# A change to a kernel

A Trainium2 kernel in Tile. Each change is traced through the code before it is run; then its result is given, and at the end why.

## The inputs

From the reference program:

~~~python
D_MODEL = 1024
BATCH = 1
SEQ = 256
DEPTH = 2
N_A_LAYERS = DEPTH // 2
N_B_LAYERS = DEPTH - N_A_LAYERS
A_CHUNK = 128
A_GROUPS = 8
A_WIDTH = 2 * D_MODEL
A_GROUP_DIM = A_WIDTH // A_GROUPS
B_HEADS = 16
B_HEAD_DIM = D_MODEL // B_HEADS
B_BLOCK = 256
B_TOPK = 3
B_QCHUNK = 32
N_EXPERTS = 64
TOP_K = 8
N_GROUPS = 8
TOPK_GROUPS = 4
EXPERT_DIM = 256
SHARED_DIM = 256
ROUTED_SCALE = 2.5
MOE_ROW_BLOCK = 128
RMS_EPS = 1e-6
LN_EPS = 1e-5
NEG_INF = -1e30
kernel_name = 'hybrid_gmlp_moba_moe_yoco'
_drawn_inputs = setup_inputs
def setup_inputs(seed: int = 0) -> dict:
    key = jax.random.key(seed)
    ks = jax.random.split(key, 32)
    f32 = jnp.float32
    def nrm(k, shape, s):
        return jax.random.normal(k, shape, f32) * s
    D = D_MODEL
    return {
        'x': nrm(ks[0], (BATCH, SEQ, D), 1.0),
        'c': nrm(ks[1], (BATCH, D), 1.0),
        'ada_w': nrm(ks[2], (DEPTH, D, 6 * D), 0.2 * D ** -0.5),
        'ada_b': nrm(ks[3], (DEPTH, 6 * D), 0.02),
        'norm_mix': 1.0 + nrm(ks[4], (DEPTH, D), 0.02),
        'norm_ffn': 1.0 + nrm(ks[5], (DEPTH, D), 0.02),
        'a_w_in': nrm(ks[6], (N_A_LAYERS, D, 2 * A_WIDTH), D ** -0.5),
        'a_b_in': nrm(ks[7], (N_A_LAYERS, 2 * A_WIDTH), 0.02),
        'a_ln_g': 1.0 + nrm(ks[8], (N_A_LAYERS, A_WIDTH), 0.02),
        'a_ln_b': nrm(ks[9], (N_A_LAYERS, A_WIDTH), 0.02),
        'a_w_s': nrm(ks[10], (N_A_LAYERS, A_GROUPS, A_CHUNK, A_CHUNK), 0.5 * A_CHUNK ** -0.5),
        'a_b_s': 1.0 + nrm(ks[11], (N_A_LAYERS, A_GROUPS, A_CHUNK), 0.02),
        'a_w_out': nrm(ks[12], (N_A_LAYERS, A_WIDTH, D), A_WIDTH ** -0.5),
        'kv_norm': 1.0 + nrm(ks[13], (D,), 0.02),
        'kv_ada_w': nrm(ks[14], (D, 2 * D), 0.2 * D ** -0.5),
        'kv_ada_b': nrm(ks[15], (2 * D,), 0.02),
        'kv_w_k': nrm(ks[16], (D, D), D ** -0.5),
        'kv_w_v': nrm(ks[17], (D, D), D ** -0.5),
        'b_w_q': nrm(ks[18], (N_B_LAYERS, D, D), D ** -0.5),
        'b_w_o': nrm(ks[19], (N_B_LAYERS, D, D), D ** -0.5),
        'moe_router': nrm(ks[20], (DEPTH, D, N_EXPERTS), D ** -0.5),
        'moe_bias': nrm(ks[21], (DEPTH, N_EXPERTS), 0.01),
        'moe_w_gate': nrm(ks[22], (DEPTH, N_EXPERTS, D, EXPERT_DIM), D ** -0.5),
        'moe_w_up': nrm(ks[23], (DEPTH, N_EXPERTS, D, EXPERT_DIM), D ** -0.5),
        'moe_w_down': nrm(ks[24], (DEPTH, N_EXPERTS, EXPERT_DIM, D), EXPERT_DIM ** -0.5),
        'sh_w_gate': nrm(ks[25], (DEPTH, D, SHARED_DIM), D ** -0.5),
        'sh_w_up': nrm(ks[26], (DEPTH, D, SHARED_DIM), D ** -0.5),
        'sh_w_down': nrm(ks[27], (DEPTH, SHARED_DIM, D), SHARED_DIM ** -0.5),
        'final_norm': 1.0 + nrm(ks[28], (D,), 0.02),
    }
def setup_inputs(seed=0):
    import zlib
    import numpy as np
    out = dict(_drawn_inputs(seed))
    spreads = {}
    factors = {'norm_mix': 8.0,
     'norm_ffn': 3.374,
     'a_b_in': 8.0,
     'a_ln_g': 8.0,
     'a_ln_b': 8.0,
     'a_b_s': 8.0,
     'kv_norm': 8.0,
     'kv_ada_w': 3.145,
     'kv_ada_b': 8.0,
     'final_norm': 2.739}
    for name, (base, spread) in spreads.items():
        noise = np.random.default_rng([zlib.crc32(name.encode()), seed]).standard_normal(out[name].shape)
        drawn = base * np.exp(spread * noise) if base else spread * noise
        out[name] = __import__('jax').numpy.asarray(drawn.astype(out[name].dtype))
    for name, factor in factors.items():
        out[name] = (out[name] * factor).astype(out[name].dtype)
    return out
~~~

## The kernel

This version passes the check below. Parts that the changes do not touch are left out, as marked.

~~~python
from contextlib import ExitStack, nullcontext
import concourse.bass as bass
import concourse.tile as tile
from concourse import mybir
from concourse.bass import ds
from concourse._compat import with_exitstack
F32 = mybir.dt.float32
F32R = mybir.dt.float32r
BF16 = mybir.dt.bfloat16
I32 = mybir.dt.int32
AF = mybir.ActivationFunctionType
ALU = mybir.AluOpType
AX = mybir.AxisListType
P = 128
D = 1024
KT = 8
NE = 64
NJ = 96
RMS_EPS = 1e-6
LN_EPS = 1e-5
STATIC = (3, 3)
NPRE = 3
SDOWN = 2
LAG = 3.0
def _plan(s0):
    caps = [96] * s0
    n = NE - s0
    dyn = [160, 128, 128, 128] + [96] * 7 + [64] * 18
    dyn += [32] * (n - len(dyn))
    caps += dyn[:n]
    odd = [k for k in range(s0, NE) if caps[k] % 64]
    items = [[k] for k in range(s0, NE) if caps[k] % 64 == 0]
    first = [list(range(a, min(a + 2, s0))) for a in range(0, s0, 2)]
    for p in first:
        if len(p) == 1 and caps[p[0]] % 64:
            p.append(odd.pop())
    while odd:
        items.append([odd.pop(0)] + ([odd.pop()] if odd else []))
    cost = lambda p: sum(caps[k] for k in p) / 64 * 0.9 - len(p)
    items.sort(key=cost)
    last, items = items[:1], items[1:]
    seq = [k for p in first for k in p]
    lag = LAG + sum(cost(p) for p in first)
    while items:
        p = items.pop(-1 if lag <= 1.0 else 0)
        lag = max(0.0, lag + cost(p))
        seq += p
    seq += last[0]
    units = []
    blocks = []
    pend = None
    for k in seq:
        c = caps[k]
        base = 0
        while c - base >= 64:
            blocks.append([(k, base, 64)])
            base += 64
        if c - base:
            if pend is None:
                pend = (k, base, 32)
            else:
                blocks.append([pend, (k, base, 32)])
                pend = None
    if pend is not None:
        blocks.append([pend, None])
    for blk in blocks:
        if len(blk) == 1:
            k, base, _ = blk[0]
            units += [(k, base), (k, base + 32)]
        else:
            for s in blk:
                units.append((s[0], s[1]) if s else (NE + 1, 0))
    while len(units) % 8:
        units.append((NE + 1, 0))
    return caps, seq, blocks, units
PLANS = [_plan(s) for s in STATIC]
SAME = [STATIC.index(s) for s in STATIC]
NUS = [len(p[3]) for p in PLANS]
_TAB = {}
# ... lines 80 to 82 left out
    at = 0
    def add(name, a):
        nonlocal at
        a = np.broadcast_to(np.asarray(a, np.float32), (P, np.shape(a)[-1]))
        _TAB[name] = (at, a.shape[1])
        at += a.shape[1]
        cols.append(a)
# ... lines 90 to 109 left out
_TABV = _tab()
NTAB = _TABV.shape[1]
PK = {"c": (0, 8), "bu": (8, 16), "lng": (24, 16), "nmix0": (40, 8), "nffn0": (48, 8),
      "nmix1": (56, 8), "nffn1": (64, 8), "kvn": (72, 8),
      "adab0": (80, 32), "adab1": (112, 32), "kvab": (144, 16)}
NPK = 160
@with_exitstack
def tile_model(ctx: ExitStack, tc: tile.TileContext, A: dict, out: bass.AP):
    nc = tc.nc
    V, S, G, T = nc.vector, nc.scalar, nc.gpsimd, nc.tensor
    cst = ctx.enter_context(tc.tile_pool(name="cst", bufs=1))
    wp = ctx.enter_context(tc.tile_pool(name="wp", bufs=1))
    big = ctx.enter_context(tc.tile_pool(name="big", bufs=5))
    sb = ctx.enter_context(tc.tile_pool(name="sb", bufs=1))
    ps = ctx.enter_context(tc.tile_pool(name="ps", bufs=4, space=bass.MemoryType.PSUM))
    uid = [0]
    def nm(s):
        uid[0] += 1
        return f"{s}_{uid[0]}"
    def b8(shape=(P, KT, 256), dt=F32):
        return big.tile(list(shape), dt, tag="b8", name=nm("b8"))
    def s2(shape, dt=F32):
        return sb.tile(list(shape), dt, tag="s2", name=nm("s2"), bufs=6)
    def h1(shape, dt=F32):
        return sb.tile(list(shape), dt, tag="h1", name=nm("h1"), bufs=5)
    def sm(shape, dt=F32, tag="sm", bufs=5):
        return sb.tile(list(shape), dt, tag=tag, name=nm(tag), bufs=bufs)
    def g4(shape, dt=F32):
        return sb.tile(list(shape), dt, tag="g4", name=nm("g4"), bufs=2)
    def wk(shape=(P, 512), dt=F32):
        return ps.tile(list(shape), dt, tag="wk", name=nm("wk"), bufs=4)
    def accs():
        return [ps.tile([P, 512], F32, tag="acc", name=nm("acc"), bufs=4) for _ in range(4)]
    issued = []
    def after(back=1):
        return tc.issue_after(issued[-back]) if len(issued) >= back else nullcontext()
    def load_w(src, n=6144, xa=None, xb=None):
        wa = wb = None
        with after():
            if n >= 4096:
                wa = (xa or wp).tile([P, 4096], F32, tag="wa", name=nm("wa"), bufs=2 if xa else 3)
                ins = nc.sync.dma_start(wa, src[:, 0:4096])
            if n % 4096:
                wb = (xb or wp).tile([P, 2048], F32, tag="wb", name=nm("wb"), bufs=1 if xb else 3)
                ins = nc.sync.dma_start(wb, src[:, n - 2048:n])
        issued.append(ins.ins)
        return wa, wb
    def load_cols(src, i, n, k=KT):
        wa, wb = load_w(src[:, i * 6144:i * 6144 + n], n)
        if wa is not None:
            wa = wa.rearrange("p (k n) -> p k n", k=k)
        if wb is not None:
            wb = wb.rearrange("p (k n) -> p k n", k=k if k == KT else 2)
        return wa, wb
    nsplit = [0]
    def halves(src, pool, eng=None):
        a, b = src.shape[1], src.shape[2]
        t = pool.tile([P, 2, a, b], F32R, tag="scr", name=nm("scr"), bufs=4)
        S.copy(t[:, 0], src)
        nsplit[0] += 1
        (eng or (G if nsplit[0] % 4 == 0 else V)).tensor_tensor(t[:, 1], src, t[:, 0], ALU.subtract)
        return t
    def mm3(out, lhs, rhs, start, stop):
        T.matmul(out, lhs[0], rhs[0], start=start, stop=False, skip_group_check=True)
        T.matmul(out, lhs[0], rhs[1], start=False, stop=False, skip_group_check=True)
        T.matmul(out, lhs[1], rhs[0], start=False, stop=stop, skip_group_check=True)
    pk = cst.tile([P, NPK], F32, name="pk")
    nc.sync.dma_start(pk, A["pk"])
    xt = cst.tile([P, 2, D], F32, name="xt")
    tab = cst.tile([P, NTAB], F32, name="tab")
    def tb(name, rows=P):
        a, n = _TAB[name]
        return tab[0:rows, a:a + n]
    def pkc(name):
        a, n = PK[name]
        return pk[:, a:a + n]
    onesf = cst.tile([P, P], F32, name="onesf")
    G.memset(onesf, 1.0)
    ident = cst.tile([P, P], F32, name="ident")
    G.affine_select(ident, onesf, [[-1, P]], ALU.is_equal, 0.0, base=0, channel_multiplier=1)
    identb = cst.tile([P, P], BF16, name="identb")
    V.tensor_copy(identb, ident)
    onesb = cst.tile([P, P], BF16, name="onesb")
    G.memset(onesb, 1.0)
    c64b = cst.tile([P, NE], BF16, name="c64b")
    G.memset(c64b, 64.0)
    tri = cst.tile([P, P], BF16, name="tri")
    G.affine_select(tri, onesb, [[1, P]], ALU.is_ge, 0.0, base=0, channel_multiplier=-1)
    tris = cst.tile([NE, NE], BF16, name="tris")
    G.affine_select(tris, onesb[0:NE, 0:NE], [[1, NE]], ALU.is_gt, 0.0, base=0, channel_multiplier=-1)
    mhalf = cst.tile([P, 2], F32, name="mhalf")
    G.memset(mhalf, -0.5)
    pidxb = cst.tile([NE, 1], BF16, name="pidxb")
    G.iota(pidxb, [[0, 1]], base=0, channel_multiplier=1, allow_small_or_imprecise_dtypes=True)
    cs = cst.tile([P, KT], F32, name="cs")
    S.activation(cs, pkc("c"), AF.Silu)
    def ada_block(wsrc, biasT, i, dstT, nt=3, gate=None, quiet=False):
        wa, wb = load_w(wsrc, 6144 if nt == 3 else 4096)
        wav = wa.rearrange("p (k n) -> p k n", k=KT)
        sa = s2((P, 512))
        if not quiet:
            V.tensor_scalar(wav[:, 0, :], wav[:, 0, :], cs[:, 0:1], None, ALU.mult)
            for k in range(1, KT):
                V.scalar_tensor_tensor(sa if k == KT - 1 else wav[:, 0, :], wav[:, k, :], cs[:, k:k + 1],
                                       wav[:, 0, :], ALU.mult, ALU.add)
        sb_ = None
        sums = [(wav, sa)] if quiet else []
        if wb is not None:
            sb_ = h1((P, 256))
            sums.append((wb.rearrange("p (k n) -> p k n", k=KT), sb_))
        for w, o in sums:
            for k in range(KT):
# ... lines 222 to 225 left out
        def part(c, n):
            return sa[:, c:c + n] if c < 512 else sb_[:, c - 512:c - 512 + n]
        def finish():
            n = 2 * min([nt] + list(gate or {}))
# ... lines 230 to 236 left out
            for j, (r, dst) in (gate or {}).items():
                pg = wk((P, 256))
                T.matmul(pg, onesf, part(j * 256, 256), start=True, stop=False)
                T.matmul(pg, ident[0:16, r:r + 1].to_broadcast([16, P]), gb, start=False, stop=True)
                S.copy(dst, pg)
        return finish
    gb = cst.tile([16, 256], F32, name="gb")
    adaT = [cst.tile([P, 32], F32, name=f"adaT{l}") for l in range(2)]
    kvT = cst.tile([P, 16], F32, name="kvT")
    g1 = [None, None]
    g2 = [None, None]
    def ada(l, i, quiet=False):
        gate = {}
        for j in range(3):
            n = 3 * i + j - 16
            if n == 0:
                g1[l] = g4((P, D))
            if n == 4:
                g2[l] = g4((P, D))
            if n >= 0:
                gate[j] = (8 * l + n, (g1 if n < 4 else g2)[l][:, 256 * (n % 4):256 * (n % 4) + 256])
        return ada_block(A["wada"][l, i], pkc(f"adab{l}"), i, adaT[l], 3, gate, quiet)
    def kvada(i, quiet=False):
        n = 768 if i < 2 else 512
        return ada_block(A["wkva"][:, i * 6144:i * 6144 + n * 8], pkc("kvab"), i, kvT, n // 256, None, quiet)
    def scale_of(sc, norm, name):
        a = cst.tile([P, KT], F32, name=name)
        V.scalar_tensor_tensor(a, sc, 1.0, norm, ALU.add, ALU.mult)
        return a
    def pieces(x):
        return [x[:, q // 2, 512 * (q % 2):512 * (q % 2) + 512] for q in range(4)]
    def rstd_of(xs, junk):
        ms = sm([P, 2], tag="t1", bufs=8)
        ss = sm([P, 2], tag="t1", bufs=8)
        st = sm([P, 2, 6], tag="st", bufs=1)
        for q in range(2):
            V.bn_stats(st[:, q, :], xs[q])
            S.activation(pieces(junk)[2 + q], xs[2 + q], AF.Square, accum_out=ss[:, q:q + 1])
        mv = sm([P, 2], tag="t1", bufs=8)
        V.bn_aggr(mv, st)
        V.scalar_tensor_tensor(ms[:, 0:1], mv[:, 0:1], mv[:, 0:1], mv[:, 1:2], ALU.mult, ALU.add)
        V.scalar_tensor_tensor(ms[:, 1:2], ss[:, 0:1], 1.0, ss[:, 1:2], ALU.mult, ALU.add)
# ... lines 279 to 283 left out
    def normed(xs):
        rt = b8((P, 2, D))
        r = rstd_of(xs, rt)
        ro = pieces(rt)
        for q in (0, 2, 1, 3):
            if q < 2:
                V.tensor_scalar(ro[q], xs[q], r[:, 0:1], None, ALU.mult)
            else:
                S.activation(ro[q], xs[q], AF.Copy, scale=r[:, 1:2])
        return rt, r
    def keep(xs):
        for q, o in enumerate(pieces(xt)):
            (V.tensor_copy if q % 2 else S.copy)(o, xs[q])
    def transposed(rt, tags=("wk",) * 4):
        o = []
        for c2 in range(KT // 2):
            pt = ps.tile([P, 2, 256], F32, tag=tags[c2], name=nm(tags[c2]), bufs=4)
            for cc in range(2):
                for tt in range(2):
                    c = 2 * c2 + cc
                    T.transpose(pt[:, cc, tt * P:(tt + 1) * P], rt[:, tt, c * P:(c + 1) * P], ident)
                o.append(pt[:, cc, :])
        return o
    def feature_major(rt, a, b):
        o = b8()
        for c, pt in enumerate(transposed(rt)):
            if c % 2 == 0:
                V.tensor_scalar(o[:, c, :], pt, a[:, c:c + 1], b[:, c:c + 1], ALU.mult, ALU.add)
            else:
                S.activation(o[:, c, :], pt, AF.Identity, bias=b[:, c:c + 1], scale=a[:, c:c + 1])
        return o
    def feature_major_halves(rt, mods, outs, tags=("wk",) * 4):
        pts = transposed(rt, tags)
        for (hi, lo), (a, b) in zip(outs, mods):
            for c, pt in enumerate(pts):
                S.activation(hi[:, c, :], pt, AF.Identity, bias=b[:, c:c + 1], scale=a[:, c:c + 1])
                t = h1((P, 256))
                V.scalar_tensor_tensor(t, pt, a[:, c:c + 1], hi[:, c, :], ALU.mult, ALU.subtract)
                V.tensor_scalar(lo[:, c, :], t, b[:, c:c + 1], None, ALU.add)
    def project_T(w, src, ep, pool):
        for q in range(w.shape[2] // P):
            h = halves(w[:, :, q * P:(q + 1) * P], pool)
            pu = wk((P, 256))
            for k in range(KT):
                mm3(pu, [h[:, 0, k, :], h[:, 1, k, :]], [src[0][:, k, :], src[1][:, k, :]], k == 0, k == KT - 1)
            ep(q, pu)
    def project(w, src, ep, pool, banks=None):
        for q in range(w.shape[2] // 256):
            pv = [wk((P, 256)) for _ in range(2)]
            for kh in range(2):
                h = halves(w[:, 4 * kh:4 * kh + 4, q * 256:(q + 1) * 256], pool)
                for tt in range(2):
                    for k in range(4):
                        kk = 4 * kh + k
                        c = slice(tt * P, (tt + 1) * P)
                        mm3(pv[tt], [src[0][:, kk, c], src[1][:, kk, c]], [h[:, 0, k, :], h[:, 1, k, :]], kk == 0, kk == KT - 1)
            for tt in range(2):
                ep(q, tt, pv[tt])
    def residual(x, acc, g):
        tmp = []
        for q in range(4):
            tmp.append(s2((P, 512)))
            hs = slice(512 * (q % 2), 512 * (q % 2) + 512)
            V.tensor_tensor(tmp[q], acc[q], g[:, hs], ALU.mult)
        for q, eng in enumerate((V, V, V, V)):
            xs = x[:, q // 2, 512 * (q % 2):512 * (q % 2) + 512]
            eng.tensor_tensor(xs, xs, tmp[q], ALU.add)
    def moe(l, own, xs, inps, quiet):
        def om(shape, dt=F32, tag="sm", bufs=5):
            return own.tile(list(shape), dt, tag=tag, name=nm(tag), bufs=bufs)
        caps, seq, blocks, units = PLANS[l]
        NU = len(units)
# ... lines 356 to 365 left out
        for tt in range(2):
# ... lines 367 to 370 left out
        for tt in range(2):
            for hf in range(2):
                S.activation(rh[:, tt, 512 * hf:512 * hf + 512], xs[2 * tt + hf], AF.Copy, scale=r[:, tt:tt + 1])
            V.tensor_tensor(rl[:, tt, :], rt[:, tt, :], rh[:, tt, :], ALU.subtract)
        if inps:
# ... lines 376 to 382 left out
        for tt in range(2):
# ... lines 384 to 390 left out
        for tt in range(2):
            V.max(gm[:, tt, :], gs[:, tt, :])
        V.memset(gm[:, :, 4:8], -3.0e38)
        for tt in range(2):
# ... lines 395 to 401 left out
        for tt in range(2):
            V.max(t8[:, tt, :], cm[:, tt, :])
        for tt in range(2):
# ... lines 405 to 408 left out
        T.matmul(pc[:, 0, :], tri, sel[:, 0, :], start=True, stop=True)
        T.matmul(pc[:, 1, :], tri, sel[:, 1, :], start=True, stop=False)
        T.matmul(pc[:, 1, :], onesb, sel[:, 0, :], start=False, stop=True)
        pn = wk((NE, NE + 2))
        for tt in range(2):
            T.matmul(pn[:, 0:NE], c64b, sel[:, tt, :], start=(tt == 0), stop=(tt == 1))
        for tt in range(2):
            T.matmul(pn[:, NE:NE + 1], sel[:, tt, :], c64b[:, 0:1], start=(tt == 0), stop=(tt == 1))
        slot = om([P, 2, NE], BF16, tag="slot", bufs=1)
# ... lines 418 to 430 left out
        T.matmul(po, pidxb, pr, start=True, stop=True)
# ... lines 432 to 434 left out
        for tt in range(2):
# ... lines 436 to 443 left out
        for tt in range(2):
# ... lines 445 to 449 left out
        for tt in range(2):
# ... lines 451 to 454 left out
        for tt in range(2):
            V.tensor_scalar(wsel[:, tt, :], wsel[:, tt, :], wrec[:, tt:tt + 1], 2.5, ALU.mult, ALU.mult)
        pgt = wk((NE, 256))
        for tt in range(2):
            T.transpose(pgt[:, tt * P:(tt + 1) * P], wsel[:, tt, :], ident)
        GT = om([NE, 256], tag="GT", bufs=1)
        S.copy(GT, pgt)
        pgu = wk((P, 2, NU))
        for tt in range(2):
# ... lines 464 to 482 left out
        ints = om([1, NJ + 1], I32, tag="ints", bufs=1)
        V.tensor_copy(ints[:, NJ:NJ + 1], ost[0:1, 1:2])
        tj = om([NE, NJ])
        V.tensor_scalar(tj, tb("iota", NE)[:, 0:NJ], ost[:, 0:1], None, ALU.subtract)
        inb = om([NE, NJ])
        V.tensor_scalar(inb, tj, 0.0, None, ALU.is_ge)
        ohj = om([NE, NJ], tag="ohj", bufs=1)
        V.scalar_tensor_tensor(ohj, tj, ovf, inb, ALU.is_lt, ALU.mult)
        bmj = om([NE, NJ], tag="bmj", bufs=1)
        V.tensor_scalar(tj, tj, 64.0, capc, ALU.mult, ALU.add)
        V.tensor_tensor(bmj, tj, ohj, ALU.mult)
        pe = wk((1, NJ))
        ohjb = om([NE, NJ], BF16, tag="ohjb", bufs=1)
        V.tensor_copy(ohjb, ohj)
        T.matmul(pe, pidxb, ohjb, start=True, stop=True)
        V.tensor_copy(ints[:, 0:NJ], pe)
        ends = [f() for f in quiet[:NPRE]]
        swa, swb = load_w(A["wsh"][l], 6144, None if l else own, None if l else own)
        swa = swa.rearrange("p (k n) -> p k n", k=KT)
        ends += [f() for f in quiet[NPRE:]]
        weights = {}
        gate = g2[l]
        def gated(wb):
            w = wb.rearrange("p (k n) -> p k n", k=2)
            G.tensor_tensor(w, w, gate.unsqueeze(1).to_broadcast([P, 2, D]), ALU.mult)
            return w
        def get_w(k):
            while k not in weights:
                kk = seq[len(weights)]
                if kk < STATIC[l]:
                    src = A["wexp"][l * NE + kk]
                else:
                    with after(3):
                        e = nc.sync.value_load(order[0:1, kk:kk + 1], min_val=0, max_val=NE - 1)
                    src = A["wexp"][ds(e + l * NE, 1)].rearrange("o p n -> p (o n)")
                n = len(weights)
                wa, wb = load_w(src, 6144, own if n % 5 in (2, 4) else None, own if n % 4 == 3 else None)
                weights[kk] = (wa.rearrange("p (k n) -> p k n", k=KT), gated(wb))
            return weights[k]
        acc = []
        def begin():
            acc.extend(accs())
            for q, x in enumerate(pieces(xt)):
                T.matmul(acc[q], ident, x, start=True, stop=True, skip_group_check=True)
        def shared_down():
            for k in range(2):
                for tt in range(2):
                    for hf in range(2):
                        T.matmul(acc[2 * tt + hf], hid[:, k, tt * P:(tt + 1) * P], swb[:, k, hf * 512:(hf + 1) * 512],
                                 start=False, stop=True, skip_group_check=True)
        groups = {}
        def prep(g):
            u0 = 8 * g
            oh = om([P, 2, 256], F32R, tag="oh", bufs=1)
            V.tensor_tensor(oh.rearrange("p t (u i) -> p t u i", i=32),
                            slotU[:, :, u0:u0 + 8].unsqueeze(3).to_broadcast([P, 2, 8, 32]),
                            tb("iota")[:, 1:33].unsqueeze(1).unsqueeze(1).to_broadcast([P, 2, 8, 32]), ALU.is_equal)
            pu = om([NE, 8, 32], BF16, tag="pu", bufs=2)
            V.tensor_scalar(pu, tb(f"rk{SAME[l]}", NE)[:, u0:u0 + 8].unsqueeze(2).to_broadcast([NE, 8, 32]),
                            rank, None, ALU.is_equal)
            pw = wk((P, 2, 8))
            for q in range(2):
                for tt in range(2):
                    T.matmul(pw[:, q, :], oh[:, tt, q * P:(q + 1) * P],
                             gu[:, tt, u0 + 4 * q:u0 + 4 * q + 4, :].rearrange("p u i -> p (u i)"),
                             start=(tt == 0), stop=(tt == 1))
            wm = om([P, 2, 8], tag="t2", bufs=6)
            V.tensor_tensor(wm, pw, tb("wmask").unsqueeze(1).to_broadcast([P, 2, 8]), ALU.mult)
            wr = om([P, 2], tag="t1", bufs=8)
            V.tensor_reduce(wr, wm, AX.X, ALU.add)
            ws = om([P, 2, 2], tag="ws", bufs=3)
            V.tensor_copy(ws[64:128, :, 0], wr[0:64, :])
            V.tensor_copy(ws[64:128, :, 1], wr[64:128, :])
            groups[g] = (oh, pu, ws, b8())
        def gather(g, c):
            oh, pu, ws, hg = groups[g]
            pg = wk((P, 2, 256))
            for cc in range(2):
                d = 2 * c + cc
                n = 0
                for tt in range(2):
                    for half in (rh, rl):
                        T.matmul(pg[:, cc, :], half[:, tt, d * P:(d + 1) * P], oh[:, tt, :], start=(n == 0), stop=(n == 3))
                        n += 1
            V.tensor_scalar(hg[:, 2 * c, :], pg[:, 0, :], sc2[:, 2 * c:2 * c + 1], sh2[:, 2 * c:2 * c + 1], ALU.mult, ALU.add)
            S.activation(hg[:, 2 * c + 1, :], pg[:, 1, :], AF.Identity, bias=sh2[:, 2 * c + 1:2 * c + 2],
                         scale=sc2[:, 2 * c + 1:2 * c + 2])
        def gate_up(hsrc, segs):
            pg = wk((P, 256))
            for k in range(KT):
                for q in range(2):
                    for a, n, w in segs:
                        T.matmul(pg[64 * q + a:64 * q + a + n, :], hsrc(k, a, a + n), w[0][:, k, q * 256:(q + 1) * 256],
                                 start=(k == 0), stop=(k == KT - 1))
            return pg
        def act(pg, wcol):
            hd = h1((P, 256))
            S.activation(hd[64:128, :], pg[0:64, :], AF.Silu)
            V.scalar_tensor_tensor(hd[64:128, :], pg[64:128, :], wcol, hd[64:128, :], ALU.mult, ALU.mult)
            return hd
        def flip(hd):
            pt = wk((P, 2, 64))
            for k in range(2):
                T.transpose(pt[:, k, :], hd[64:128, k * P:(k + 1) * P], ident[64:128, 64:128])
            ht = om([P, 2, 64], tag="ht", bufs=2)
            S.copy(ht, pt)
            return ht
        def down(ht, segs):
            py = wk()
            for k in range(2):
                for q in range(2):
                    for a, n, w in segs:
                        T.matmul(py[64 * q + a:64 * q + a + n, :], ht[:, k, a:a + n], w[1][:, k, q * 512:(q + 1) * 512],
                                 start=(k == 0), stop=(k == 1))
            t0 = s2((P, 512), F32R)
            S.copy(t0[0:64, :], py[0:64, :])
            V.tensor_tensor(t0[64:128, :], py[0:64, :], t0[0:64, :], ALU.subtract)
            t1 = s2((P, 512), F32R)
            S.copy(t1[64:128, :], py[64:128, :])
            V.tensor_tensor(t1[0:64, :], py[64:128, :], t1[64:128, :], ALU.subtract)
            return t0, t1
        def place(pu, idx):
            pp = wk((P, 256))
            for q in range(2):
                T.matmul(pp[64 * q:64 * q + 64, :], pu, slotT, start=True, stop=True)
            st = h1((P, 256), F32R)
            V.tensor_scalar(st, pp, idx, None, ALU.is_equal)
            return st
        def scatter(st, t01):
            for tt in range(2):
                for hf in range(2):
                    T.matmul(acc[2 * tt + hf], st[:, tt * P:(tt + 1) * P], t01[hf], start=False, stop=True,
                             skip_group_check=True)
        def segs_of(b):
            blk = blocks[b]
            if len(blk) == 1:
                return [(0, 64, get_w(blk[0][0]))]
            if blk[1] is None:
                return [(0, 64, get_w(blk[0][0]))]
            return [(0, 32, get_w(blk[0][0])), (32, 32, get_w(blk[1][0]))]
        ng = NU // 8
        prep(0)
        for c in range(4):
            gather(0, c)
        hid = g4((P, 2, 256))
        for f in range(2):
            pg = ps.tile([P, 2, 256], F32, tag="acc", name=nm("acc"), bufs=4)
            for q in range(2):
                for k in range(KT):
                    T.matmul(pg[:, q, :], swa[:, k, q * 256 + f * P:q * 256 + (f + 1) * P], hT[:, k, :],
                             start=(k == 0), stop=(k == KT - 1))
            sg = h1((P, 256))
            S.activation(sg, pg[:, 0, :], AF.Silu)
            V.tensor_tensor(hid[:, f, :], pg[:, 1, :], sg, ALU.mult)
        for f in ends:
            f()
        swb = gated(swb)
        def run(b0, b1):
            st_ht, st_y, st_s = {}, {}, {}
            segs = {}
            for b in range(b0, b1 + 2):
                if b < b1:
                    g, j = divmod(b, 4)
                    if j == 0 and g + 1 < ng:
                        prep(g + 1)
                    segs[b] = segs_of(b)
                    hg = groups[g][3]
                    pg = gate_up(lambda k, a0, a1: hg[:, k, j * 64 + a0:j * 64 + a1], segs[b])
                    hd = act(pg, groups[g][2][64:128, j // 2, j % 2:j % 2 + 1])
                if b0 <= b - 1 < b1:
                    st_y[b - 1] = down(st_ht.pop(b - 1), segs[b - 1])
                if b < b1:
                    st_ht[b] = flip(hd)
                    i0, _ = _TAB[f"idx{SAME[l]}"]
                    st_s[b] = place(groups[g][1][:, 2 * j:2 * j + 2, :].rearrange("e u i -> e (u i)"),
                                    tab[:, i0 + b:i0 + b + 1])
                if b0 <= b - 2 < b1:
                    scatter(st_s.pop(b - 2), st_y.pop(b - 2))
                if b < b1 and g + 1 < ng:
                    gather(g + 1, j)
                if b == 1:
                    begin()
                if b == SDOWN:
                    shared_down()
        nov = nc.values_load(ints[0:1, NJ:NJ + 1], min_val=0, max_val=NJ)
        run(0, nblk)
        issued.clear()
        with tc.If(nov > 0):
            with tc.For_i(0, nov, 1) as iv:
                e = nc.sync.value_load(ints[0:1, ds(iv, 1)], min_val=0, max_val=NE - 1)
                wa, wb = load_w(A["wexp"][ds(e + l * NE, 1)].rearrange("o p n -> p (o n)"), 6144, own, own)
                w = (wa.rearrange("p (k n) -> p k n", k=KT), gated(wb))
                oc = om([NE, 2], tag="t1", bufs=8)
                V.tensor_copy(oc[:, 0:1], ohj[:, ds(iv, 1)])
                V.tensor_copy(oc[:, 1:2], bmj[:, ds(iv, 1)])
                ob = om([NE, NE], BF16, tag="ob", bufs=1)
                V.tensor_copy(ob, oc[:, 0:1].to_broadcast([NE, NE]))
                bb = om([NE, P], BF16, tag="bb", bufs=1)
                V.tensor_copy(bb, oc[:, 1:2].to_broadcast([NE, P]))
                pq = wk((P, 8))
                for tt in range(2):
                    T.matmul(pq[:, tt:tt + 1], slotT[:, tt * P:(tt + 1) * P], ob[:, 0:1], start=True, stop=True)
                    T.matmul(pq[:, 2 + tt:3 + tt], GT[:, tt * P:(tt + 1) * P], oc[:, 0:1], start=True, stop=True)
                T.matmul(pq[:, 4:5], bb, onesb[0:NE, 0:1], start=True, stop=True)
                q5 = om([P, 8], tag="q5", bufs=1)
                V.tensor_copy(q5[:, 0:5], pq[:, 0:5])
                V.tensor_scalar(q5[:, 0:2], q5[:, 0:2], q5[:, 4:5], None, ALU.subtract)
                gr2 = om([P, 2, 2], F32R, tag="gr2", bufs=1)
                V.tensor_copy(gr2[:, :, 0], q5[:, 2:4])
                V.tensor_tensor(gr2[:, :, 1], q5[:, 2:4], gr2[:, :, 0], ALU.subtract)
                oh = s2((P, 2, 2, 64), F32R)
                for tt in range(2):
                    V.tensor_scalar(oh[:, tt], tb("iota")[:, 1:65].unsqueeze(1).to_broadcast([P, 2, 64]), q5[:, tt:tt + 1],
                                    None, ALU.is_equal)
                pw = wk((P, 2))
                for tt in range(2):
                    T.matmul(pw, oh[:, tt].rearrange("p r i -> p (r i)"), gr2[:, tt, :], start=(tt == 0), stop=(tt == 1))
                wc = om([P, 1], tag="t1", bufs=8)
                V.tensor_reduce(wc, pw, AX.X, ALU.add)
                hg = s2((P, KT, 64))
                for d in range(KT):
# ... lines 704 to 710 left out
                sg = [(0, 64, w)]
                pg = gate_up(lambda k, a0, a1: hg[:, k, a0:a1], sg)
                y = down(flip(act(pg, wc[64:128, :])), sg)
                ic = om([P, 1], tag="t1", bufs=8)
                V.tensor_tensor(ic, tb("half"), q5[:, 4:5], ALU.add)
                scatter(place(ob, ic), y)
        issued.clear()
        return acc
    def phase(name):
        return tc.tile_pool(name=name, bufs=1, reuse_waits="tile")
    later = [lambda i=i: ada(0, i) for i in range(3, 8)]
    later += [lambda: kvada(0)]
    begun = []
    def fill(n=1):
        for f in begun:
            f()
        begun[:] = [f() for f in later[:n]]
        del later[:n]
    with phase("pb") as pool:
        ends = [ada(0, 0)]
        nc.sync.dma_start(xt, A["x"].rearrange("(a p) d -> p a d", p=P))
        ends += [ada(0, 1), ada(0, 2)]
        nc.sync.dma_start(gb, A["gb"])
        for f in ends:
            f()
        wT = pool.tile([P, 8, P], F32, tag="wT", name="wT")
# ... lines 737 to 740 left out
        hT = [pool.tile([P, KT, 256], F32R, tag="hh", name=nm("hh"), bufs=2) for _ in range(2)]
# ... lines 742 to 758 left out
        def u_out(c, pu):
            S.activation(uT[c // 8][:, c % 8, :], pu, AF.Gelu_apprx_tanh, bias=pkc("bu")[:, c:c + 1])
        c = 0
        for i in range(3):
            for w in load_cols(A["win"], i, 6144 if i < 2 else 4096):
                if w is not None:
                    project_T(w, hT, lambda q, pu: u_out(c + q, pu), pool)
                    c += w.shape[2] // P
            fill()
            if i == 0:
                nc.sync.dma_start(tab, A["tab"])
        c = 0
        for i in range(3):
            for w in load_cols(A["win"][:, 16384:], i, 6144 if i < 2 else 4096):
                if w is None:
                    continue
# ... lines 775 to 777 left out
                def v_out(q, tt, pv):
                    dst = v[tt][:, c + q * 256:c + q * 256 + 256]
                    V.tensor_tensor(dst, pv, bv[:, q * 256:q * 256 + 256], ALU.add)
                    S.activation(dst, dst, AF.Gelu_apprx_tanh)
                project(w, hT, v_out, pool)
                c += n
            fill()
        for tt in range(2):
            st = pool.tile([P, 4, 6], F32, tag="bn", name=nm("bn"), bufs=2)
            for q in range(4):
                V.bn_stats(st[:, q, :], v[tt][:, q * 512:(q + 1) * 512])
            mv = sm([P, 2], tag="t1", bufs=8)
            V.bn_aggr(mv, st)
            rs = sm([P, 1], tag="t1", bufs=8)
            V.tensor_scalar(rs, mv[:, 1:2], LN_EPS, None, ALU.add)
            rs2 = sm([P, 1], tag="t1", bufs=8)
            G.tensor_tensor(rs2, rs, mhalf[:, 0:1], ALU.pow)
            V.tensor_scalar(v[tt], v[tt], mv[:, 0:1], rs2, ALU.subtract, ALU.mult)
        acc = accs()
        dc = 0
        for i in range(3):
            wa, wb = load_cols(A["wout"], i, 6144 if i < 2 else 4096, 4)
            for q in range(6 if wb is not None else 4):
                w = wa[:, q:q + 1, :] if q < 4 else wb[:, q - 4:q - 3, :]
                pp = wk((P, 2, P))
                for tt in range(2):
                    T.matmul(pp[:, tt, :], v[tt][:, dc * P:(dc + 1) * P], wT[:, dc // 2, :], start=True, stop=True)
                u = uT[dc // 8][:, dc % 8, :]
                sv = h1((P, 2, P))
                V.scalar_tensor_tensor(sv, pp, pkc("lng")[:, dc:dc + 1], t2[:, dc:dc + 1, :].to_broadcast([P, 2, P]),
                                       ALU.mult, ALU.add)
                V.tensor_tensor(u, u, sv.rearrange("p a b -> p (a b)"), ALU.mult)
                y = s2((P, 2, 256), F32R)
                S.copy(y[:, 0, :], u)
                V.tensor_tensor(y[:, 1, :], u, y[:, 0, :], ALU.subtract)
                h = halves(w, pool)
                for tt in range(2):
                    for hf in range(2):
                        cs_ = slice(tt * P, (tt + 1) * P)
                        ns_ = slice(hf * 512, (hf + 1) * 512)
                        mm3(acc[2 * tt + hf], [y[:, 0, cs_], y[:, 1, cs_]], [h[:, 0, 0, ns_], h[:, 1, 0, ns_]],
                            dc == 0, dc == 15)
                dc += 1
            fill()
        fill(0)
        residual(xt, acc, g1[0])
    def qkvo(i):
        return load_cols(A["wqkvo"], i, 6144 if i < 5 else 2048)
    with phase("pm0") as own:
        acc = moe(0, own, pieces(xt), False, [lambda i=i: kvada(i, True) for i in (1, 2)] + [lambda i=i: ada(1, i, True) for i in range(3)])
    got = [qkvo(i) for i in range(3)]
    with phase("pe") as pool:
        later += [lambda i=i: ada(1, i) for i in range(3, 7)]
        scm = scale_of(adaT[1][:, 8:16], pkc("nmix1"), "scm1")
        sck = scale_of(kvT[:, 8:16], pkc("kvn"), "sck")
        rt, _ = normed(acc)
        hk = [b8(dt=F32R) for _ in range(2)]
        hq = [pool.tile([P, KT, 256], F32R, tag="hh", name=nm("hh"), bufs=2) for _ in range(2)]
        keep(acc)
        feature_major_halves(rt, [(sck, kvT[:, 0:8]), (scm, adaT[1][:, 0:8])], [hk, hq], ("wk", "wk", "acc", "acc"))
        msk = sm([P, P], tag="msk", bufs=1)
        G.memset(msk, 0.0)
        G.affine_select(msk, msk, [[-1, P]], ALU.is_ge, -1.0e30, base=0, channel_multiplier=1)
        kT = b8()
        vt = b8((P, 2, D))
        def k_out(c, pu):
            S.copy(kT[:, c, :], pu)
        def v_out(c, tt, pv):
            (V.tensor_copy if tt else S.copy)(vt[:, tt, c:c + 256], pv)
        project_T(got[0][0], hk, k_out, pool)
        project_T(got[0][1], hk, lambda q, pu: k_out(4 + q, pu), pool)
        fill()
        project_T(got[1][0][:, :, 0:256], hk, lambda q, pu: k_out(6 + q, pu), pool)
        project(got[1][0][:, :, 256:512], hk, lambda q, tt, pv: v_out(0, tt, pv), pool)
        project(got[1][1], hk, lambda q, tt, pv: v_out(256, tt, pv), pool)
        fill()
        project(got[2][0], hk, lambda q, tt, pv: v_out(512 + 256 * q, tt, pv), pool)
        oT = (b8(dt=F32R), b8(dt=F32R))
        def ac(shape):
            return ps.tile(list(shape), F32, tag="acc", name=nm("acc"), bufs=4)
        def queries(pu):
            qT = s2((P, 2, 256))
            G.memset(qT[64:128, 0, :], 0.0)
            G.memset(qT[0:64, 1, :], 0.0)
            V.tensor_scalar(qT[0:64, 0, :], pu[0:64, :], 0.125, None, ALU.mult)
            S.activation(qT[64:128, 1, :], pu[64:128, :], AF.Copy, scale=0.125)
            return qT
        def soft(hp, qT):
            pms = []
            for par in range(2):
                sx = ac((P, 384))
                T.matmul(sx[:, 0:128], qT[:, par, 0:128], kT[:, hp, 0:128], start=True, stop=True)
                T.matmul(sx[:, 128:384], qT[:, par, 128:256], kT[:, hp, :], start=True, stop=True)
                pm = pool.tile([P, 384], F32, tag="pm", name=nm("pm"), bufs=4)
                sv = sx.rearrange("p (a b) -> p a b", b=P)
                V.tensor_tensor(sv[:, 0:3:2, :], sv[:, 0:3:2, :], msk.unsqueeze(1).to_broadcast([P, 2, P]), ALU.add)
                mx = sm([P, 2], tag="t1", bufs=8)
                V.tensor_reduce(mx[:, 0:1], sx[:, 0:128], AX.X, ALU.max, negate=True)
                V.tensor_reduce(mx[:, 1:2], sx[:, 128:384], AX.X, ALU.max, negate=True)
                sums = sm([P, 2], tag="t1", bufs=8)
                S.activation(pm[:, 0:128], sx[:, 0:128], AF.Exp, bias=mx[:, 0:1], accum_out=sums[:, 0:1])
                S.activation(pm[:, 128:384], sx[:, 128:384], AF.Exp, bias=mx[:, 1:2], accum_out=sums[:, 1:2])
                rc = sm([P, 2], tag="t1", bufs=8)
                V.reciprocal(rc, sums)
                V.tensor_scalar(pm[:, 0:128], pm[:, 0:128], rc[:, 0:1], None, ALU.mult)
                V.tensor_scalar(pm[:, 128:384], pm[:, 128:384], rc[:, 1:2], None, ALU.mult)
                pms.append(pm)
            return pms
        def mix(hp, pms):
            pts = []
            for pm in pms:
                tp = wk((P, 384))
                for q in range(3):
                    T.transpose(tp[:, q * P:(q + 1) * P], pm[:, q * P:(q + 1) * P], ident)
                pT = s2((P, 384))
                S.copy(pT, tp)
                pts.append(pT)
            po = wk((P, 256))
            for par in range(2):
                h = 2 * hp + par
                o = po[64 * par:64 * par + 64, :]
                T.matmul(o, vt[:, 0, h * 64:h * 64 + 64], pts[par][:, 0:256], start=True, stop=False)
                T.matmul(o[:, 128:256], vt[:, 1, h * 64:h * 64 + 64], pts[par][:, 256:384], start=False, stop=True)
            S.copy(oT[0][:, hp, :], po)
            V.tensor_tensor(oT[1][:, hp, :], po, oT[0][:, hp, :], ALU.subtract)
        asked, ready = [], []
        def attend(hp, pu):
            if pu is not None:
                asked.append((hp, queries(pu)))
            if len(ready) and hp > 1:
                mix(*ready.pop(0))
            if asked and asked[0][0] < hp:
                ready.append((asked[0][0], soft(*asked[0])))
                del asked[0]
        project_T(got[2][1], hq, attend, pool)
        fill()
        wa, wb = qkvo(3)
        project_T(wa, hq, lambda q, pu: attend(2 + q, pu), pool)
        fill()
        project_T(wb, hq, lambda q, pu: attend(6 + q, pu), pool)
        wa, wb = qkvo(4)
        fill(0)
        _, wc = qkvo(5)
        attend(8, None)
        attend(9, None)
        acc = accs()
        for q, x in enumerate(pieces(xt)):
            T.matmul(acc[q], ident, x, start=True, stop=True, skip_group_check=True)
        c = 0
        for w in (wa, wb, wc):
            for q in range(w.shape[2] // 256):
                hf, off = divmod(c, 512)
                for kh in range(2):
                    wq = w[:, 4 * kh:4 * kh + 4, q * 256:(q + 1) * 256]
                    G.tensor_tensor(wq, wq, g1[1][:, c:c + 256].unsqueeze(1).to_broadcast([P, 4, 256]), ALU.mult)
                    h = halves(wq, pool, V)
                    for tt in range(2):
                        for k in range(4):
                            cs_ = slice(tt * P, (tt + 1) * P)
                            mm3(acc[2 * tt + hf][:, off:off + 256], [oT[0][:, 4 * kh + k, cs_], oT[1][:, 4 * kh + k, cs_]],
                                [h[:, 0, k, :], h[:, 1, k, :]], False, True)
                c += 256
    with phase("pm1") as own:
        acc = moe(1, own, acc, True, [lambda: ada(1, 7, True)])
    fn = b8((P, D))
    nc.sync.dma_start(fn, A["fnorm"].to_broadcast([P, D]))
    yt = b8((P, 2, D))
    r = rstd_of(acc, yt)
    yo = pieces(yt)
    for q in range(4):
        c = slice(512 * (q % 2), 512 * (q % 2) + 512)
        V.scalar_tensor_tensor(yo[q], acc[q], r[:, q // 2:q // 2 + 1], fn[:, c], ALU.mult, ALU.mult)
        nc.sync.dma_start(out[q // 2 * P:(q // 2 + 1) * P, c], yo[q])
def _layout(inputs):
    import numpy as np
    f = {k: np.asarray(v) for k, v in inputs.items()}
    def cols(v):
        return np.ascontiguousarray(v.reshape(-1, P).T)
    def kmajor(w):
        return w.reshape(-1, P, w.shape[1]).transpose(1, 0, 2)
    def split(w, parts):
        t = kmajor(w)
        o, a = [], 0
        for n in parts:
            o.append(t[:, :, a:a + n].reshape(P, -1))
            a += n
        return np.ascontiguousarray(np.concatenate(o, axis=1))
    order = np.concatenate([np.arange(D) + D * i for i in (0, 1, 3, 4, 2, 5)])
    shift = order[:4 * D]
    P3 = (512, 256, 512, 256, 512)
    a = {}
    a["x"] = f["x"][0]
    a["pk"] = np.concatenate([cols(f["c"][0]), cols(f["a_b_in"][0, :2048]), cols(f["a_ln_g"][0]),
                              cols(f["norm_mix"][0]), cols(f["norm_ffn"][0]), cols(f["norm_mix"][1]),
                              cols(f["norm_ffn"][1]), cols(f["kv_norm"]),
                              cols(f["ada_b"][0][shift]), cols(f["ada_b"][1][shift]), cols(f["kv_ada_b"])], axis=1)
    a["tab"] = _TABV
    a["wada"] = np.stack([np.stack([split(f["ada_w"][l][:, order[768 * i:768 * i + 768]], (512, 256)) for i in range(8)])
                          for l in range(2)])
    a["gb"] = f["ada_b"].reshape(2, 6, 4, 256)[:, [2, 5]].reshape(16, 256)
# ... lines 978 to 988 left out
    def expert(g, u, d):
        gu = np.concatenate([kmajor(g), kmajor(u)], axis=2).reshape(P, -1)
        return np.concatenate([gu, kmajor(d).reshape(P, -1)], axis=1)
# ... lines 992 to 999 left out
def kernel(**inputs):
    import concourse.bacc as _bacc
    from concourse.bass_utils import run_bass_kernel_spmd as _run
    nc = _bacc.Bacc("TRN2", target_bir_lowering=False, num_devices=1)
    lay = _layout(inputs)
    arrays = {f"in_{k}_dram": v for k, v in lay.items()}
    A = {k: nc.dram_tensor(f"in_{k}_dram", v.shape, mybir.dt.from_np(v.dtype), kind="ExternalInput").ap()
         for k, v in lay.items()}
    o = nc.dram_tensor("out_0_dram", (256, D), F32, kind="ExternalOutput").ap()
# ... lines 1009 to 1013 left out
~~~

## The check

Each version is built for the chip and then run in the instruction-level simulator with its race detector on. The run must end, and the outputs must be finite and agree with the reference within bounds. A version can fail by a data race, a semaphore race, a deadlock, NaN or inf, wrong values, a read of memory that it has not written, or a refusal by the build. The simulator fills memory that was never written with NaN and refuses most reads of bytes that still belong to an earlier tile. Tile gives a tile its slot at its first write; tiles of one tag take their slots in the order in which the code first writes them, while other ready work may be reordered; a deadlock over slots is found when the kernel is built.

## Change 1, to the kernel above

~~~diff
--- before.py
+++ after.py
@@ -20,7 +20,8 @@
 LN_EPS = 1e-5
 STATIC = (3, 3)
 NPRE = 3
-SDOWN = 2
+SDOWN = 6
+SRES = 24
 LAG = 3.0
 def _plan(s0):
     caps = [96] * s0
@@ -516,14 +517,13 @@
                         e = nc.sync.value_load(order[0:1, kk:kk + 1], min_val=0, max_val=NE - 1)
                     src = A["wexp"][ds(e + l * NE, 1)].rearrange("o p n -> p (o n)")
                 n = len(weights)
-                wa, wb = load_w(src, 6144, own if n % 5 in (2, 4) else None, own if n % 4 == 3 else None)
+                wa, wb = load_w(src, 6144, own if n % 5 in (2, 4 - l) else None, own if n % 4 == 3 - l else None)
                 weights[kk] = (wa.rearrange("p (k n) -> p k n", k=KT), gated(wb))
             return weights[k]
         acc = []
-        def begin():
-            acc.extend(accs())
+        def residual():
             for q, x in enumerate(pieces(xt)):
-                T.matmul(acc[q], ident, x, start=True, stop=True, skip_group_check=True)
+                T.matmul(acc[q], ident, x, start=False, stop=True, skip_group_check=True)
         def shared_down():
             for k in range(2):
                 for tt in range(2):
@@ -608,10 +608,10 @@
             st = h1((P, 256), F32R)
             V.tensor_scalar(st, pp, idx, None, ALU.is_equal)
             return st
-        def scatter(st, t01):
+        def scatter(st, t01, start=False):
             for tt in range(2):
                 for hf in range(2):
-                    T.matmul(acc[2 * tt + hf], st[:, tt * P:(tt + 1) * P], t01[hf], start=False, stop=True,
+                    T.matmul(acc[2 * tt + hf], st[:, tt * P:(tt + 1) * P], t01[hf], start=start, stop=True,
                              skip_group_check=True)
         def segs_of(b):
             blk = blocks[b]
@@ -657,13 +657,15 @@
                     st_s[b] = place(groups[g][1][:, 2 * j:2 * j + 2, :].rearrange("e u i -> e (u i)"),
                                     tab[:, i0 + b:i0 + b + 1])
                 if b0 <= b - 2 < b1:
-                    scatter(st_s.pop(b - 2), st_y.pop(b - 2))
+                    if b == 2:
+                        acc.extend(accs())
+                    scatter(st_s.pop(b - 2), st_y.pop(b - 2), b == 2)
                 if b < b1 and g + 1 < ng:
                     gather(g + 1, j)
-                if b == 1:
-                    begin()
                 if b == SDOWN:
                     shared_down()
+                if b == SRES:
+                    residual()
         nov = nc.values_load(ints[0:1, NJ:NJ + 1], min_val=0, max_val=NJ)
         run(0, nblk)
         issued.clear()
@@ -827,7 +829,7 @@
         acc = moe(0, own, pieces(xt), False, [lambda i=i: kvada(i, True) for i in (1, 2)] + [lambda i=i: ada(1, i, True) for i in range(3)])
     got = [qkvo(i) for i in range(3)]
     with phase("pe") as pool:
-        later += [lambda i=i: ada(1, i) for i in range(3, 7)]
+        later += [lambda i=i: ada(1, i) for i in range(3, 8)]
         scm = scale_of(adaT[1][:, 8:16], pkc("nmix1"), "scm1")
         sck = scale_of(kvT[:, 8:16], pkc("kvn"), "sck")
         rt, _ = normed(acc)
@@ -910,7 +912,7 @@
                 ready.append((asked[0][0], soft(*asked[0])))
                 del asked[0]
         project_T(got[2][1], hq, attend, pool)
-        fill()
+        fill(2)
         wa, wb = qkvo(3)
         project_T(wa, hq, lambda q, pu: attend(2 + q, pu), pool)
         fill()
@@ -938,7 +940,7 @@
                                 [h[:, 0, k, :], h[:, 1, k, :]], False, True)
                 c += 256
     with phase("pm1") as own:
-        acc = moe(1, own, acc, True, [lambda: ada(1, 7, True)])
+        acc = moe(1, own, acc, True, [])
     fn = b8((P, D))
     nc.sync.dma_start(fn, A["fnorm"].to_broadcast([P, D]))
     yt = b8((P, 2, D))
~~~

### Trace

1. The hunks in order.
 - Constants: `SDOWN` 2 to 6, new `SRES = 24`.
 - `get_w`: the residues that select `own` for tags `wa` and `wb` become `(2, 4 - l)` and `3 - l`. For l=0 they are unchanged.
 - `begin` becomes `residual`: four identity matmuls into the `acc` banks with `start=False`, and `accs()` moves out of it.
 - `scatter` gains a `start` argument.
 - `run`: `accs()` and the first scatter (start=True) come at b=2, `shared_down` at b=6, `residual` at b=24.
 - `later` for phase pe grows to `range(3, 8)`, one `fill()` becomes `fill(2)`, and the quiet list of the second `moe` becomes empty.

2. The block list for `STATIC` = 3 is worked out first, since the moved calls depend on it. Caps: experts 0..2 have 96, 3 has 160, 4..6 have 128, 7..13 have 96, 14..31 have 64, 32..63 have 32. The sum is 288+160+384+672+1152+1024 = 3680, or 57.5 blocks, so there are 58. `range(b0, b1 + 2)` reaches 59, so b=24 and b=6 both occur.

3. Order of experts. `first` is [0,1] and [2], and [2] takes `odd.pop()` = 63. The remaining odd list pairs as [3,62], [7,61] ... [13,55], then [32,54], [33,53], [34,52], [35,51] and so on, with 43 single. The [32,54] kind costs 0.9-2 = -1.1 and sorts first; [32,54] becomes `last`. Lag starts at 3.0+0.7-0.2 = 3.5, so pop(0) gives [33,53], then [34,52] at 2.4 and [35,51] at 1.3. `seq` begins 0, 1, 2, 63, 33, 53, 34, 52, 35, 51.

4. Blocks from that: block 0 = (0), block 1 = (1), block 2 = (0,1), block 3 = (2), block 4 = (2,63), block 5 = (33,53), block 6 = (34,52). Load indices n: expert 0 is n=0, 1 is n=1, 2 is n=2, 63 is n=3, 33 is n=4.

5. Accumulator start. At b=2, `acc.extend(accs())` is followed by scatter of block 0 with start=True. Each of the four matmuls writes 128 partitions by 512 fp32, one whole bank. The Trainium skill's PSUM page says a first matmul with the start flag clears the bits over its bank and overwrites, and later ones add. Every element is covered, so the later `start=False` writes at b=3.., 6 and 24 add correctly. The sum is the same set of terms as before. This closes.

6. Do the identity matmuls at b=24 read live data? `xt` is a `cst` tile written by the mixer's `residual` in layer 0. For layer 1 its refresh lies in or near left-out lines under `if inps:`; those are partly left out, so nothing is claimed from them. The new inner name `residual` shadows the outer function only inside `moe`, which does not call the outer one.

7. `shared_down` at b=6 reads `hid` and `swb`. Which slot does `swb` hold, and who wants it in between? In layer 0: `load_w(A["wsh"][l], 6144, None if l else own, None if l else own)` passes `own`, and `load_w` allocates `(xb or wp).tile([P, 2048], ..., tag="wb", bufs=1 if xb else 3)`. So `swb` holds the only `wb` slot of `own`. `gated(swb)` works in place and keeps that slot.

8. The next tile of that tag in `own` comes from `own if n % 4 == 3 - l`, which for l=0 is n=3, expert 63. Its DMA into `wb` can begin only after the last reader of `swb`, the `shared_down` matmuls, has finished. n=3 is first requested at b=4, by `segs_of(4)`.

9. Old timing: `shared_down` was issued at b=2, after scatter of block 0. Blocks 0 to 2 use n=0 and n=1 only, so `swb` could be released before block 4 needed its weights. The old order was satisfiable.

10. New timing: iteration 5 runs `down(st_ht.pop(4), segs[4])`, whose matmuls read `w[1]` of both segments of block 4, the second being the n=3 `wb`. Iteration 6 runs `scatter` of block 4 into all four `acc` tiles, and only then `shared_down`, which writes the same four tiles.

11. Can the scheduler lift `shared_down` above scatter of block 4 and so free the slot? Both write the full tile `acc[2 * tt + hf]`. Tile records write-after-write dependencies between accesses to one tile, so every `shared_down` matmul follows the scatter of blocks 0 to 4 on that tile. Reordering applies to ready work, and this is not ready.

12. The cycle is then: DMA of `wb` for n=3 waits for release of `swb`; the release waits for `shared_down`; `shared_down` waits for scatter of block 4; that needs `t0`, `t1` from `down` of block 4; `down` reads `wb` for n=3. Does another slot exist? `bufs=1` in `own`, and `wp`'s three slots belong to another pool. No exit is printed.

13. Does layer 1 share it? There `swb` comes from `wp` with three `wb` slots. n=0 and n=1 take the other two, n=2 goes to `own` (2 == 3-1), and n=3 can follow release of expert 0 after block 2's down. The sum of its holders permits progress, so layer 0 is the decisive one.

14. `wa` slots: `swa` is read only by the hidden-layer matmuls before `run`, so in layer 0 n=2 and n=4 find room in the two `own` slots. The `hid` tile, tag `g4` with two buffers, is held to b=6; no other `g4` tile is first written in `run`. No trouble here.

15. The `fill` change: phase pe now has five entries, and `fill()`, `fill()`, `fill(2)`, `fill()` take 1+1+2+1 = 5, while `fill(0)` finishes the last. `ada(1,7)` gives n=5,6,7 and writes into `g2[1]`, which `ada(1,6)` created at n=4. In `moe` 1, `ends` is simply empty. This holds together.

16. Weighing: the accumulation rewrite and the ada move are sound in the printed lines. The delay of `shared_down` to 6 closes a loop through the single `wb` slot of `own` in layer 0, on every schedule. A slot cycle is found when the kernel is built, before any value could be wrong. The forecast is a deadlock.

Verdict before the run: it deadlocks (chance of passing: 4 in 100).

### Result

The version deadlocked.

~~~text
DeadlockException: Deadlock detected!
Tile wb_437_2772 (needed by I-2773, InstDMACopy from kernel.py::155) is waiting for a slot of tag 'wb' of pool 'pm0' (bufs=1); all of that tag's slots are held by wb_341_2262.
Tile pu_491_3169 (needed by I-3170, InstTensorScalarPtr from kernel.py::541) is waiting for a slot of tag 'pu' of pool 'pm0' (bufs=2); all of that tag's slots are held by pu_376_2485, pu_430_2746.
Tile oh_490_3167 (needed by I-3168, InstTensorTensor from kernel.py::537) is waiting for a slot of tag 'oh' of pool 'pm0' (bufs=1); all of that tag's slots are held by oh_429_2744.
If the tiles on a line above must be live at the same time, raise bufs= for their tag or give some of them another tag.
  line 1011, in kernel: with tile.TileContext(nc) as tc:
~~~

## Trying a fix

Steps 7 to 12 found it. `wb_341_2262` is `swb`; `wb_437_2772` is the n=3 load in layer 0, queued on `pm0`'s one slot. The `pu` and `oh` lines follow from that stall. A repair needs n=3 placed in `wp`, so `SDOWN = 6` can stay.

~~~diff
--- before.py
+++ after.py
@@ -518,5 +518,5 @@
                     src = A["wexp"][ds(e + l * NE, 1)].rearrange("o p n -> p (o n)")
                 n = len(weights)
-                wa, wb = load_w(src, 6144, own if n % 5 in (2, 4 - l) else None, own if n % 4 == 3 - l else None)
+                wa, wb = load_w(src, 6144, own if n % 5 in (2, 4 - l) else None, own if n % 4 == 3 - l and n > 3 - 3 * l else None)
                 weights[kk] = (wa.rearrange("p (k n) -> p k n", k=KT), gated(wb))
             return weights[k]
~~~

In layer 0, n=3 takes a `wp` slot freed by `down` of block 2, so block 4 reaches its scatter and `shared_down` releases `swb`. The first `own` request becomes n=7, for block 6, which none of that needs. Loads n=4 to 6 follow blocks 2 and 4 through three `wp` slots. Layer 1 keeps n=2 in `own`. Remaining risks are a hidden slot limit around `fill(2)`, where six `s2` tiles just fit, and rounding in the new sum order. A pass is likely. Chance of passing: 83 in 100.

The patched version passed the check.

The run confirms that the circle over `wb` is open and that `SDOWN = 6`, `SRES`, the start=True scatter and the `fill(2)` move pass together; no hunk was tested alone, and the patched version was not run on a chip. The patch cures the fault. It gives up n=3's place in `own` in layer 0: that load waits for a `wp` slot, and n=5, which could take a slot freed by `down` of block 2 while n=3 was in `own`, now needs one freed by `down` of block 4. Placing n=3 in `wp` is one repair and not, as the try says, a needed one: the message itself names a larger `bufs` or another tag, which was not tried. The printed code shows no second place to mend.

## Why change 1 failed

The rule comes from the message and the code: a tile in a one-slot tag keeps its slot until its last reader has run, so that reader may not depend on any later tile sent there.

Before the change, the same one-slot tag stood there and n=3 went to it in layer 0. `SDOWN = 2` protected these lines: it put `shared_down` behind block 0's scatter only, which needs n=0.

On a chip. The build stops while the instructions are being ordered, so no program exists and nothing reaches a chip.

The trace in hindsight. The cause was right; steps 7, 8, 10 and 11 decided it: sole slot, n=3 for block 4, and `shared_down` behind block 4's scatter. Recounted, 3680 rows, 57.5 so 58 blocks, and `seq` beginning 0, 1, 2, 63, 33, 53 hold.

Step 13 is thin: it follows layer 1 only to n=3, while n=5 also wants a `wp` slot beside `swb`, n=3 and n=4. It can take n=3's slot after `down` of block 4, and the patched version passed with layer 1 at `SDOWN = 6`. Step 6 left the layer 1 refresh of `xt` to left-out lines; the pass settles that doubt for the check.

To carry over. When the last read of a tile is moved later, find the next tile that must wait for its slot and check that nothing the moved read depends on needs that tile. Here the dependence ran through accumulations into the same PSUM tiles.
